# A change to a kernel

A Trainium2 kernel in raw Bass. Each change is traced through the code before it is run; then its result is given, and at the end why.

## The inputs

From the reference program:

~~~python
D_MODEL = 1024
BATCH = 1
SEQ = 256
DEPTH = 2
N_MIXERS = 2
N_RET_LAYERS = (DEPTH + 1) // 2
N_CONV_LAYERS = DEPTH // 2
RET_HEADS = D_MODEL // 256
RET_QK_DIM = D_MODEL // RET_HEADS
RET_V_DIM = 2 * D_MODEL // RET_HEADS
RET_CHUNK = 128
ROPE_BASE = 10000.0
CONV_WIDTH = 31
FF_DIM = 7 * D_MODEL // 2
N_EXPERTS = 8
TOP_K = 2
EPS = 1e-6
kernel_name = "hybrid_retention_conformer_moe"
_drawn_inputs = setup_inputs
def setup_inputs(seed: int = 0) -> dict:
    key = jax.random.key(seed)
    ks = jax.random.split(key, 20)
    f32 = jnp.float32
    D, F, E = D_MODEL, FF_DIM, N_EXPERTS
    ret_in = 2 * RET_HEADS * RET_QK_DIM + 2 * RET_HEADS * RET_V_DIM
    ret_v = RET_HEADS * RET_V_DIM
    def nrm(k, shape, fan_in):
        return jax.random.normal(k, shape, f32) * (fan_in ** -0.5)
    def gain(k, shape):
        return 1.0 + 0.02 * jax.random.normal(k, shape, f32)
    def bias(k, shape):
        return 0.02 * jax.random.normal(k, shape, f32)
    return {
        "x": jax.random.normal(ks[0], (BATCH, SEQ, D), f32),
        "positions": jnp.broadcast_to(jnp.arange(SEQ, dtype=jnp.int32)[None, :], (BATCH, SEQ)),
        "norm_mix_g": gain(ks[1], (DEPTH, D)),
        "norm_ffn_g": gain(ks[2], (DEPTH, D)),
        "final_norm_g": gain(ks[3], (D,)),
        "ret_w_in": nrm(ks[4], (N_RET_LAYERS, D, ret_in), D),
        "ret_w_out": nrm(ks[5], (N_RET_LAYERS, ret_v, D), ret_v),
        "conv_w_pw1": nrm(ks[6], (N_CONV_LAYERS, D, 2 * D), D),
        "conv_b_pw1": bias(ks[7], (N_CONV_LAYERS, 2 * D)),
        "conv_w_dw": nrm(ks[8], (N_CONV_LAYERS, CONV_WIDTH, D), CONV_WIDTH),
        "conv_b_dw": bias(ks[9], (N_CONV_LAYERS, D)),
        "conv_ln_g": gain(ks[10], (N_CONV_LAYERS, D)),
        "conv_ln_b": bias(ks[11], (N_CONV_LAYERS, D)),
        "conv_w_pw2": nrm(ks[12], (N_CONV_LAYERS, D, D), D),
        "conv_b_pw2": bias(ks[13], (N_CONV_LAYERS, D)),
        "ffn_w_gu": nrm(ks[14], (N_RET_LAYERS, D, 2 * F), D),
        "ffn_w_down": nrm(ks[15], (N_RET_LAYERS, F, D), F),
        "moe_w_router": nrm(ks[16], (N_CONV_LAYERS, D, E), D),
        "moe_w_gu": nrm(ks[17], (N_CONV_LAYERS, E, D, 2 * F), D),
        "moe_w_down": nrm(ks[18], (N_CONV_LAYERS, E, F, D), F),
    }
def setup_inputs(seed=0):
    import zlib
    import numpy as np
    out = dict(_drawn_inputs(seed))
    spreads = {}
    factors = {'final_norm_g': 9.07,
     'conv_b_pw1': 3.942,
     'conv_ln_g': 2.844,
     'conv_ln_b': 6.661,
     'conv_b_pw2': 4.827}
    for name, (base, spread) in spreads.items():
        noise = np.random.default_rng([zlib.crc32(name.encode()), seed]).standard_normal(out[name].shape)
        drawn = base * np.exp(spread * noise) if base else spread * noise
        out[name] = __import__('jax').numpy.asarray(drawn.astype(out[name].dtype))
    for name, factor in factors.items():
        out[name] = (out[name] * factor).astype(out[name].dtype)
    return out
~~~

## The kernel

This version passes the check below. Parts that the changes do not touch are left out, as marked.

~~~python
import numpy as np
import concourse.bass as bass
from concourse import mybir
from contextlib import ExitStack
SEQ, D, P = 256, 1024, 128
TILES = SEQ // P
HEADS, DQK, DV = 4, 256, 512
FF, NE = 3584, 8
TAPS = 31
EPS = 1e-6
BANK = 512
DC = D // P
RAW, SPLIT = 6, 3
BLK = 2048
STEPS = FF // BANK
STEP_BLOCKS = 6
B_OUT = 2 * (6 * D // BANK)
B_FFN = B_OUT + 2 * D // 256
B_PW1 = B_FFN + STEPS * STEP_BLOCKS
B_PW2 = B_PW1 + 8
B_MOE = B_PW2 + 4
# ... lines 22 to 25 left out
HALF = P // 2
VECTOR_CHUNKS = 5
# ... lines 28 to 33 stand in the diff
def trunk(nc, x, positions, norm_mix_g, norm_ffn_g, final_norm_g, ret_w_in, ret_w_out, conv_w_pw1,
          conv_b_pw1, conv_w_dw, conv_b_dw, conv_ln_g, conv_ln_b, conv_w_pw2, conv_b_pw2, ffn_w_gu,
# ... lines 36 to 39 left out
    with ctx:
        ctx.enter_context(nc.allow_non_contiguous_dma(reason="small vectors"))
        cursor = [(nc.sbuf_base + 63) // 64 * 64]
        def at(name, shape, dt, where=None):
            size = int(np.prod(shape[1:])) * 4
            off = cursor[0] if where is None else where
            if where is None:
                cursor[0] += (size + 63) // 64 * 64
            assert off + size <= nc.sbuf_usable_end, (name, off + size)
            return nc.alloc_sbuf_tensor_at(name, shape, dt, offset=off)
        raw = [at(f"raw{i}", [P, BLK], f32) for i in range(RAW)]
        whi = [at(f"whi{i}", [P, BLK], f32r) for i in range(SPLIT)]
        wlo = [at(f"wlo{i}", [P, BLK], f32r) for i in range(SPLIT)]
# ... lines 53 to 57 left out
        xh, xl, xmix = xx[:, :, :, 0:P], xx[:, :, :, P:2 * P], xx[:, :, :, HALF:HALF + P]
# ... lines 59 to 63 left out
        smallT = at("smallT", [P, 48], f32)
# ... lines 65 to 71 left out
        stage_at = cursor[0]
# ... lines 73 to 87 left out
        S = at("S", [P, 2, 384], f32, r_at + 8192)
# ... lines 89 to 110 left out
        warm = at("warm", [P, 2], f32, conv_at + 16384 + 9152 + 12288)
# ... lines 112 to 115 left out
        m_at = conv_at + 24576
# ... lines 117 to 141 left out
        token = at("token", [P, 3], f32, m_at + 21312)
        row_of = at("row_of", [P, NE, 2], i32, m_at + 21376)
        mark = at("mark", [P, TILES, NE], f32, m_at + 21632)
        twice = at("twice", [P, NE], f32, m_at + 21696)
        both = at("both", [P, TILES], f32, m_at + 21760)
        cell = at("cell", [P, 2, TILES], f32, m_at + 21824)
        second = at("second", [P, 2, TILES], f32, m_at + 21888)
        address = at("address", [P, 2, TILES], i32, m_at + 21952)
        doubled = at("doubled", [P, NE, 2], f32, m_at + 22016)
        low = at("low", [P, NE, 2], f32, m_at + 22080)
        folded = at("folded", [P, NE, 2], f32, m_at + 22144)
        xb0 = at("xb0", [P, DC, 2 * P], f32r, conv_at + 16384)
        xb1 = at("xb1", [P, DC, 2 * P], f32r, z_at)
        acc = at("acc", [P, D], f32, m_at + 12288)
        side_hid = at("side_hid", [P, TILES, BANK], f32, conv_at + 4096)
# ... lines 157 to 167 stand in the diff
        L = {n: sem(f"ld_{n}") for n in ("x0", "x1", "pos", "gain0", "gain1", "gain2", "gain3", "gain4", "mats", "ident",
                                         "freq", "decay", "small", "wdw", "bias2", "wr", "route")}
# ... lines 170 to 219 left out
        lnb_ps = sem("lnb_ps")
# ... lines 221 to 240 left out
        xeh_done = sem("xeh_done")
        xel_done = sem("xel_done")
# ... lines 243 to 288 left out
        DOWN_R = [[bank[2], bank[3]], [bank[4], bank[5]]]
        DOWN = [[bank[4], bank[5]], [bank[6], bank[7]]]
# ... lines 291 to 296 stand in the diff
        SCAT_MAIN = [bank[1], bank[4], bank[3], bank[5]]
        ROWS_MAIN = [bank[0], bank[2]]
# ... lines 299 to 308 left out
        block = ctx.enter_context(nc.Block())
        @block.sync
# ... lines 311 to 321 stand in the diff
                return w[bass.ds(row, 256), :].rearrange("(c p) n -> p c n", p=P)
            for n in range(12):
                for half in range(2):
                    load(2 * n + half, cols(ret_w_in[0], half, n * BANK))
                if n == 0:
                    sp.dma_start(posi[:, :], positions[0].rearrange("(t p) -> p t", p=P)).then_inc(L["pos"], 16)
                    sp.dma_start(freq[:, :], c_freq.partition_broadcast(P)).then_inc(L["freq"], 16)
                    for i, w in enumerate((conv_b_dw, conv_ln_g, conv_ln_b)):
                        sp.dma_start(small[i * DC:(i + 1) * DC, :], w[0].rearrange("(c p) -> c p", p=P)).then_inc(L["small"], 16)
                    sp.dma_start(small[3 * DC:5 * DC, :], conv_b_pw1[0].rearrange("(c p) -> c p", p=P)).then_inc(L["small"], 16)
                    sp.dma_start(small[5 * DC:6 * DC, :], norm_ffn_g[1].rearrange("(c p) -> c p", p=P)).then_inc(L["small"], 16)
                    sp.dma_start(wdw[:, :, :], conv_w_dw[0].rearrange("k (c p) -> (k c) p", p=P)
# ... lines 334 to 347 stand in the diff
                down(ffn_w_down[0], B_FFN + 8, i, i)
            down(ffn_w_down[0], B_PW1 - 2, STEPS - 1)
            for b in range(8):
                q, half = b // 2, b % 2
                sp.wait_ge(lo_done, B_PW1 + b - RAW + 1)
                slot_ = (B_PW1 + b) % RAW
                for g in range(2):
                    col = g * D + q * QUARTER
                    sp.dma_start(raw[slot_][:, :].rearrange("p (c g n) -> p c g n", c=4, g=2)[:, :, g, :],
                                 conv_w_pw1[0, half * 512:(half + 1) * 512, col:col + QUARTER]
                                 .rearrange("(c p) n -> p c n", p=P)).then_inc(arrived[slot_], 16)
            for r in range(4):
# ... lines 360 to 375 stand in the diff
            side_x = expert_at(SIDE)
            side_g, side_d = expert(moe_w_gu, side_x), expert(moe_w_down, side_x)
            def side_load(base, k, half, n, six):
                if k < 2:
                    load(base, cols(side_g, half, n * BANK + k * FF), six)
                else:
                    load(base, rows(side_d, n * BANK + half * 256), six)
            def mixed_steps(i, w, wg, wd):
                six, n = ROUND * i + 4 * w, 2 * i + w
                for k in range(3):
                    b = B_MAIN + 4 + MIXED * k
                    gu(wg, b, 3 * w + k + 1, six)
                    down(wd, b + 4, 3 * w + k, six)
# ... lines 389 to 407 left out
            for t in range(TILES):
                for h in range(2):
                    sp.wait_ge(z_done, 16 + 2 * t + h + 1)
                    cols = slice(h * BANK, (h + 1) * BANK)
                    sp.dma_start(out[0, t * P:(t + 1) * P, cols], z[:, t, cols]).then_inc(out_done, 16)
            sp.wait_ge(out_done, 64)
# ... lines 414 to 493 left out
        def _(act):
# ... lines 495 to 502 left out
            def squares(k, tiles=range(TILES)):
                for t in tiles:
                    if k == 0:
                        act.wait_ge(L[f"x{t}"], 16)
                        act.wait_ge(mhalf_set, 2)
                    else:
                        act.wait_ge(res_done, 2 * (k - 1 if k < 4 else k - 1 + NE) + t + 1)
# ... lines 510 to 522 stand in the diff
                        act.wait_ge(zT_done, 4 * k + 2 * t + q + 1)
                        nc.scalar.activation(xh[:, 4 * q:4 * q + 4, t, :],
                                             bank[2 * t + q][:, :].rearrange("p (c n) -> p c n", c=4),
                                             ACT.Copy).then_inc(xh_done, 1)
# ... lines 527 to 541 left out
            for n in range(1, 12):
                hi(2 * n)
                hi(2 * n + 1)
                if n == 1:
                    act.wait_ge(small_ps, 1)
                    nc.scalar.activation(smallT[:, :], bank[4][:, 256:304], ACT.Copy).then_inc(small_sb, 1)
                    nc.scalar.activation(wdwT[:, :], bank[4][:, 0:248], ACT.Copy).then_inc(small_sb, 1)
# ... lines 549 to 556 left out
            for h in range(HEADS):
                act.wait_ge(qkT_done, 2 * h + 1)
                nc.scalar.activation(qT[:, 2 * h:2 * h + 2, :], bank[QKT[2 * h]][:, :].rearrange("p (c n) -> p c n", c=2),
                                     ACT.Copy).then_inc(qTc, 1)
# ... lines 561 to 566 left out
            def oTh_evac(h):
                for t in range(TILES):
                    act.wait_ge(oT_ps, 2 * h + t + 1)
                    nc.scalar.activation(oTh[:, 4 * h:4 * h + 4, t * P:(t + 1) * P],
                                         bank[6 + t][:, :].rearrange("p (c n) -> p c n", c=4), ACT.Copy).then_inc(oTh_done, 1)
# ... lines 572 to 644 left out
            def gate_sigmoid(q):
                act.wait_ge(pe_done, B_PW1 + 2 * q + 2)
                for m in range(2):
                    c = 2 * q + m
                    nc.scalar.activation(sig[:, c % 4, :], bank[pw1_bank(q) + 2 + m][:, 0:SEQ], ACT.Sigmoid,
                                         bias=smallT[:, 4 * DC + c:4 * DC + c + 1]).then_inc(sig_done, 1)
# ... lines 651 to 664 left out
            def tap_out(c):
                act.wait_ge(tap_done, taps_to(c))
                nc.scalar.activation(y[:, c, :], bank[c][:, 0:SEQ], ACT.Identity,
                                     bias=smallT[:, c:c + 1]).then_inc(y_pe, 1)
# ... lines 669 to 673 left out
            for m in range(8, len(PE_TAPS)):
                build(m)
                c, k = PE_TAPS[m]
                if k == 10 and c < 7:
                    hi(B_PW2 + c - VECTOR_CHUNKS + 1)
# ... lines 679 to 681 left out
            nc.scalar.activation(warm[:, 0:1], smallT[:, 0:1], ACT.Silu)
# ... lines 683 to 685 left out
            for t in range(TILES):
                act.wait_ge(lnr_done, 1)
                nc.scalar.activation(diag[:, t, :], ident, ACT.Copy, scale=lnv[:, 1, t:t + 1]).then_inc(lnd_done, 1)
            for c in range(DC):
                act.wait_ge(yn_done, c + 1)
                own(nc.scalar.activation(y[:, c, :], y[:, c, :], ACT.Silu, bias=smallT[:, 2 * DC + c:2 * DC + c + 1],
                                         scale=smallT[:, DC + c:DC + c + 1]))
# ... lines 693 to 698 stand in the diff
                act.wait_ge(zT_done, 12 + 2 * t + 1)
                nc.scalar.activation(hT32[:, 0:4, t * P:(t + 1) * P],
                                     bank[2 * t][:, :].rearrange("p (c n) -> p c n", c=4), ACT.Copy).then_inc(hT32_done, 1)
            squares(3, (1,))
            for t in range(TILES):
                act.wait_ge(lgT_ps, t + 1)
                nc.scalar.activation(lgT[:, t * P:(t + 1) * P], bank[4 + t][0:NE, 0:P], ACT.Copy).then_inc(lgT_done, 1)
            for t in range(TILES):
                act.wait_ge(z_done, 12 + 2 * t + 2)
# ... lines 708 to 715 stand in the diff
                    nc.scalar.activation(xh[:, 4 * q:4 * q + 4, 0, :], banks[q][:, :].rearrange("p (c n) -> p c n", c=4),
                                         ACT.Copy).then_inc(xeh_done, 1)
            def xh_gathered2(n):
                act.wait_ge(gather2_ps, n + 1)
                for q in range(2):
                    last = nc.scalar.activation(xh[:, 4 * q:4 * q + 4, 1, :],
                                                bank[2 + q][:, :].rearrange("p (c n) -> p c n", c=4), ACT.Copy)
                last.then_inc(xeh2_done, 1)
            def ohT_evac(e, tiles):
                act.wait_ge(ohT_ps, e + 1)
                nc.scalar.activation(onehotT[:, 0:tiles, :],
                                     bank[6][:, 0:tiles * SEQ].rearrange("p (s n) -> p s n", s=tiles),
                                     ACT.Copy).then_inc(ohT_done, 1)
            def y_hi(used):
                act.wait_ge(pe_done, used)
                for n in range(2):
                    nc.scalar.activation(yh[:, 0, n * BANK:(n + 1) * BANK], DOWN[0][n][:, :], ACT.Copy).then_inc(yh_done, 1)
            def y_hi2(used):
                act.wait_ge(pe_done, used)
                for n in range(2):
                    last = nc.scalar.activation(yh[:, 1, n * BANK:(n + 1) * BANK], DOWN[1][n][:, :], ACT.Copy)
                last.then_inc(y2h_done, 1)
            def expert(e, tiles):
                six, done = STEPS * e, STEPS * e + STEPS
                with act.If(e > 0):
# ... lines 741 to 748 stand in the diff
                ohT_evac(e, tiles)
                with act.Fori(0, STEPS - 1) as i:
# ... lines 751 to 759 left out
            def gate_out(s, before):
# ... lines 761 to 763 left out
                nc.scalar.activation(gate_in, bank[0][:, :], ACT.Copy).then_inc(silu_done, 1)
            def up_out(before):
                act.wait_ge(pe_done, before)
                nc.scalar.activation(up_in, bank[2][:, :], ACT.Copy).then_inc(hid_done, 1)
            def gate_silu(s):
                act.wait_ge(hT_ps, 2 * s + 1)
                nc.scalar.activation(gateT, bank[0][:, 0:2 * P].rearrange("p (c n) -> p c n", c=4),
                                     ACT.Silu).then_inc(silu_done, 1)
            def hidT_hi(s):
                act.wait_ge(hid_done, 2 * s)
                nc.scalar.activation(hT[:, :, 0, HALF:P], hidT, ACT.Copy).then_inc(hTh_done, 1)
            def expert_few(e):
# ... lines 776 to 783 stand in the diff
                up_out(B_MOE + 4 + 6 * six)
                gate_silu(done)
                ohT_evac(e, 1)
                with act.Fori(0, STEPS - 1) as i:
# ... lines 788 to 798 left out
            def side_gates_out(before):
                act.wait_ge(pe_done, before)
                nc.scalar.activation(side_hid[:, 1, :], SIDE_BANKS[1][:, :], ACT.Copy).then_inc(gate1_out, 1)
                nc.scalar.activation(side_hid[:, 0, :], SIDE_BANKS[0][:, :], ACT.Silu)
            def side_gate_silu(n):
                act.wait_ge(gate1_ps, n)
                nc.scalar.activation(side_hid[:, 1, :], SIDE_BANKS[1][:, :], ACT.Silu).then_inc(side_silu_done, 1)
# ... lines 806 to 864 left out
            def side_y_hi():
                act.wait_ge(side_done, 1)
                act.wait_ge(tile1_free, 2 * MAINS)
                for n in range(2):
                    nc.scalar.activation(yh[:, 0, n * BANK:(n + 1) * BANK], SIDE_DOWN[0][n][:, :], ACT.Copy).then_inc(yh_done, 1)
                nc.scalar.activation(yh[:, 1, :], acc[:, :], ACT.Copy).then_inc(side_yh_done, 1)
            def last_round(kind):
# ... lines 872 to 876 left out
                with act.Fori(1, 3) as j:
                    plain_step(s + 4 + j, kind, six + j)
                hidden_hi(s + STEPS, kind)
# ... lines 880 to 886 stand in the diff
                nc.scalar.activation(z[:, t, :], z[:, t, :], ACT.Copy, scale=rstd[:, t:t + 1]).then_inc(zn_done, 1)
            act.wait_ge(zn_done, 2)
# ... lines 889 to 894 stand in the diff
                    expert_few(e)
                with act.Else():
# ... lines 897 to 920 left out
            nc.scalar.activation(onehotT[:, 0, :], bank[5][:, 0:SEQ], ACT.Copy).then_inc(ohT_done, 1)
            act.wait_ge(side_ohT_ps, 1)
            nc.scalar.activation(side_onehotT[:, :, :], bank[4][:, :].rearrange("p (s n) -> p s n", s=2),
                                 ACT.Copy).then_inc(side_ohT_done, 1)
            act.wait_ge(side_gather_ps, 1)
            for q in range(4):
                for t, xb in enumerate((xb0, xb1)):
                    nc.scalar.activation(xb[:, 2 * q:2 * q + 2, 0:P], SIDE_ROWS[q][:, :, t, :],
                                         ACT.Copy).then_inc(side_xh_done, 1)
# ... lines 930 to 954 left out
        @block.vector
        def _(dve):
            seq = [0]
            def own(ins):
# ... lines 959 to 967 stand in the diff
                nc.vector.tensor_scalar(ms[:, t:t + 1], ss[:, t:t + 1], 1.0 / D, EPS, ALU.mult, ALU.add).then_inc(ms_done, 1)
            def normalise(k, t, halves=(0, 1)):
                dve.wait_ge(L[f"gain{k}"], 16)
                dve.wait_ge(rstd_done, 2 * k + t + 1)
                for h in halves:
                    cols = slice(h * BANK, (h + 1) * BANK)
                    nc.vector.scalar_tensor_tensor(z[:, t, cols], res[:, t, cols], rstd[:, t:t + 1],
                                                   gains[:, k % 2, cols], ALU.mult, ALU.mult).then_inc(z_done, 1)
# ... lines 976 to 981 left out
            def xl_evac(k, tiles=range(TILES)):
                for t in tiles:
                    for q in range(2):
                        dve.wait_ge(xh_done, 4 * k + 2 * t + q + 1)
                        nc.vector.tensor_tensor(xl[:, 4 * q:4 * q + 4, t, :],
                                                bank[2 * t + q][:, :].rearrange("p (c n) -> p c n", c=4),
                                                xh[:, 4 * q:4 * q + 4, t, :].bitcast(f32),
                                                ALU.subtract).then_inc(xl_done, 1)
            def normalise_first(t):
                dve.wait_ge(gain_ps, 1)
                dve.wait_ge(rstd_done, t + 1)
                for h in range(2):
                    cols = slice(h * BANK, (h + 1) * BANK)
# ... lines 995 to 1025 left out
            def rope(n):
# ... lines 1027 to 1029 left out
                for t in range(TILES):
                    src = bank[2 * (n % 3) + t][:, :].rearrange("p (a d) -> p a d", a=4)
# ... lines 1032 to 1062 left out
            def head(h):
# ... lines 1064 to 1072 left out
                for t in range(TILES):
                    m = 2 * h + t
                    nc.vector.scalar_tensor_tensor(o[:, h, t, :], bank[OB[h] + t][:, :], mv[:, m, 0:1], sg[:, h, t, :],
                                                   ALU.subtract, ALU.mult).then_inc(o_free, 1)
            def oTl_evac(h):
                for t in range(TILES):
                    dve.wait_ge(oTh_done, 2 * h + t + 1)
                    nc.vector.tensor_tensor(oTl[:, 4 * h:4 * h + 4, t * P:(t + 1) * P],
                                            bank[6 + t][:, :].rearrange("p (c n) -> p c n", c=4),
                                            oTh[:, 4 * h:4 * h + 4, t * P:(t + 1) * P].bitcast(f32),
                                            ALU.subtract).then_inc(oTl_done, 1)
# ... lines 1084 to 1102 left out
            def residual(n, used, banks=DOWN):
                for t in range(TILES):
# ... lines 1105 to 1108 left out
                    for h in range(2):
                        cols = slice(h * BANK, (h + 1) * BANK)
# ... lines 1111 to 1117 left out
            def add_banks(t, banks):
                for h in range(2):
                    cols = slice(h * BANK, (h + 1) * BANK)
                    last = nc.vector.tensor_tensor(res[:, t, cols], banks[t][h][:, :], res[:, t, cols], ALU.add)
                last.then_inc(res_done, 1)
            def times_gain(k, t):
                dve.wait_ge(L[f"gain{k}"], 16)
                dve.wait_ge(res_done, 2 * k - 1 + t)
                for h in range(2):
                    cols = slice(h * BANK, (h + 1) * BANK)
                    nc.vector.tensor_tensor(z[:, t, cols], res[:, t, cols], gains[:, k % 2, cols], ALU.mult).then_inc(z_done, 1)
# ... lines 1129 to 1165 left out
            def vl(c):
                dve.wait_ge(vh_done, c + 1)
                nc.vector.tensor_tensor(xl[:, c, :, :], y[:, c, :].rearrange("p (t n) -> p t n", t=TILES),
                                        xh[:, c, :, :].bitcast(f32), ALU.subtract).then_inc(vl_done, 1)
# ... lines 1170 to 1254 left out
            for c in range(DC):
                nc.vector.tensor_tensor(y[:, c, :], y[:, c, :], bank[0][:, 0:SEQ], ALU.subtract).then_inc(yc_done, 1)
# ... lines 1257 to 1260 left out
            dve.wait_ge(lnb_ps, 1)
            for c in range(DC):
# ... lines 1263 to 1265 left out
                if c in (4, 6):
                    lo(B_PW2 + c // 2 - 1)
            for c in range(DC - 2, DC):
                vl(c)
            lo(B_PW2 + 3)
            dve.wait_ge(L["bias2"], 16)
            for t in range(TILES):
# ... lines 1273 to 1278 stand in the diff
            add_banks(1, DOWN)
            mean_square(3, 0)
# ... lines 1281 to 1338 left out
            for t in range(TILES):
                dve.wait_ge(zh_done, t + 1)
                nc.vector.scalar_tensor_tensor(zl[:, t, :], z[:, t, :], rstd[:, t:t + 1], zh[:, t, :].bitcast(f32),
                                               ALU.mult, ALU.subtract).then_inc(zl_done, 1)
            first_onehot(1).then_inc(onehot_done, 1)
            count = bank[5][:, 2 * NE:3 * NE]
            nc.vector.tensor_copy(rk[:, 6, 0, :], count)
            nc.vector.tensor_copy(rk[:, 6, 1, :], iota[:, 0:NE])
# ... lines 1347 to 1352 stand in the diff
            tied = w64[:, 0, 1, :].rearrange("p (a b) -> p a b", a=NE)
            nc.vector.tensor_tensor(more, of_f, of_e, ALU.is_gt)
# ... lines 1355 to 1360 left out
            def in_order(dst, src, rows):
                picked = w64[:, :, :, :].rearrange("p i t (a b) -> p (i t) a b", a=NE)[:, 0:rows]
                own(nc.vector.tensor_tensor(picked, src.unsqueeze(2).to_broadcast([P, rows, NE, NE]),
                                            perm[:, :, :].unsqueeze(1).to_broadcast([P, rows, NE, NE]), ALU.mult))
# ... lines 1365 to 1389 left out
            def shares():
# ... lines 1391 to 1393 left out
                own(nc.vector.reciprocal(tot[:, 2:2 + TILES], tot[:, 0:TILES]))
                for t in range(TILES):
# ... lines 1396 to 1406 stand in the diff
                    last = nc.vector.tensor_tensor(xl[:, 4 * q:4 * q + 4, 1, :],
                                                   bank[2 + q][:, :].rearrange("p (c n) -> p c n", c=4),
                                                   xh[:, 4 * q:4 * q + 4, 1, :].bitcast(f32), ALU.subtract)
                last.then_inc(xel2_done, 1)
            def y_lo(e):
                for n in range(2):
                    dve.wait_ge(yh_done, 2 * e + n + 1)
                    cols = slice(n * BANK, (n + 1) * BANK)
                    nc.vector.tensor_tensor(yl[:, 0, cols], DOWN[0][n][:, :], yh[:, 0, cols].bitcast(f32),
                                            ALU.subtract).then_inc(yl_done, 1)
            def y_lo2(n2):
                dve.wait_ge(y2h_done, n2 + 1)
                for n in range(2):
                    cols = slice(n * BANK, (n + 1) * BANK)
                    last = nc.vector.tensor_tensor(yl[:, 1, cols], DOWN[1][n][:, :], yh[:, 1, cols].bitcast(f32), ALU.subtract)
                last.then_inc(y2l_done, 1)
            def accumulate(e, banks=SCAT, share_at=None, halves=(0, 1)):
                for n in halves:
                    dve.wait_ge(scat_ps, 2 * e + n + 1)
                    for t in range(TILES):
                        cols = slice(n * BANK, (n + 1) * BANK)
                        last = nc.vector.scalar_tensor_tensor(res[:, t, cols], banks[2 * t + n][:, :],
                                                              comb[:, t, bass.ds(e if share_at is None else share_at, 1)],
                                                              res[:, t, cols],
# ... lines 1431 to 1434 left out
            def expert(e, tiles):
                six, done = STEPS * e, STEPS * e + STEPS
                with dve.If(e > 0):
# ... lines 1438 to 1446 stand in the diff
                lo(B_MOE + 5, six)
                with dve.Fori(0, STEPS - 1) as i:
# ... lines 1449 to 1460 left out
            def hidT_lo(s):
                dve.wait_ge(hTh_done, s)
                nc.vector.tensor_tensor(hT[:, :, 0, P:P + HALF], hidT, hT[:, :, 0, HALF:P].bitcast(f32),
                                        ALU.subtract).then_inc(hTl_done, 1)
            def expert_few(e):
# ... lines 1466 to 1474 stand in the diff
                lo(B_MOE + 5, six)
                with dve.Fori(0, STEPS - 1) as i:
# ... lines 1477 to 1503 left out
            def side_sum(n):
                dve.wait_ge(tile1_done, n)
                for h in range(2):
                    cols = slice(h * BANK, (h + 1) * BANK)
# ... lines 1508 to 1553 left out
            def side_y_lo():
                for n in range(2):
                    dve.wait_ge(yh_done, 2 * SIDE + n + 1)
                    cols = slice(n * BANK, (n + 1) * BANK)
                    nc.vector.tensor_tensor(yl[:, 0, cols], SIDE_DOWN[0][n][:, :], yh[:, 0, cols].bitcast(f32),
                                            ALU.subtract).then_inc(yl_done, 1)
                dve.wait_ge(side_yh_done, 1)
                nc.vector.tensor_tensor(yl[:, 1, :], acc[:, :], yh[:, 1, :].bitcast(f32), ALU.subtract).then_inc(side_yl_done, 1)
# ... lines 1562 to 1570 left out
            def row_addresses():
# ... lines 1572 to 1582 left out
                own(nc.vector.tensor_tensor(cell[:, 1, :], both[:, :], cell[:, 0, :], ALU.subtract))
                own(nc.vector.tensor_scalar(second[:, :, :], cell[:, :, :], 2.0 * NE * (P + 1) + 0.5, 1.0 - 2.0 * NE * P,
                                            ALU.is_gt, ALU.mult))
                for t in range(TILES):
# ... lines 1587 to 1597 stand in the diff
                need = need_of(dve, e)
                with dve.If(need < 1):
# ... lines 1600 to 1606 left out
                xl_gathered(e + 1)
# ... lines 1608 to 1657 left out
        def _(pe):
# ... lines 1659 to 1672 left out
            def columns(base, acc, half, ready=None, tiles=TILES, six=0):
                pe.wait_ge(hi_done, base + 1 + 6 * six)
                for t in range(tiles):
# ... lines 1676 to 1678 left out
                    if t == 0:
                        pe.wait_ge(lo_done, base + 1 + 6 * six)
                    last = columns_lo(base, acc[t], half, t, FULL)
                last.then_inc(pe_done, 1)
            def rows(base, ah, al, first_chunk, start, stop, six=0, banks=DOWN):
                pe.wait_ge(hi_done, base + 1 + 6 * six)
                slot_ = base % SPLIT
                for t in range(TILES):
                    for c in range(2):
                        kc = first_chunk + c
                        for n in range(2):
                            wh = whi[slot_][:, c * D + n * BANK:c * D + (n + 1) * BANK]
                            nc.tensor.matmul(banks[t][n][:, :], ah[:, kc, t, :], wh, start=start and c == 0, stop=False)
                            nc.tensor.matmul(banks[t][n][:, :], al[:, kc, t, :], wh, start=False, stop=False)
                    if t == 0:
                        pe.wait_ge(lo_done, base + 1 + 6 * six)
                    for c in range(2):
                        for n in range(2):
                            wl = wlo[slot_][:, c * D + n * BANK:c * D + (n + 1) * BANK]
                            last = nc.tensor.matmul(banks[t][n][:, :], ah[:, first_chunk + c, t, :], wl,
                                                    start=False, stop=stop and c == 1)
                    if stop and t == 0:
                        last.then_inc(half_down, 1)
                last.then_inc(pe_done, 1)
            def nothing(dst):
                return nc.tensor.matmul(dst[:, 0:4], zeros[:, 0:P], zeros[:, 0:4], start=False, stop=True)
            def block_columns(base, dst, half, t, kind, six):
                columns_hi(base, dst, half, t, kind)
                pe.wait_ge(lo_done, base + 1 + 6 * six)
                return columns_lo(base, dst, half, t, kind)
            def expert_gates(base, half, need, six):
                pe.wait_ge(hi_done, base + 1 + 6 * six)
# ... lines 1711 to 1716 left out
            def expert_ups(base, half, need, six):
                pe.wait_ge(hi_done, base + 1 + 6 * six)
# ... lines 1719 to 1745 left out
            def block_rows(base, first_chunk, stop, t, kind, six, down=DOWN, start=False, hid_T=hT):
                rows_hi(base, first_chunk, t, kind, down, start, hid_T)
                pe.wait_ge(lo_done, base + 1 + 6 * six)
                return rows_lo(base, first_chunk, stop, t, kind, down, hid_T)
            def expert_rows(base, first_chunk, stop, need, six):
                pe.wait_ge(hi_done, base + 1 + 6 * six)
# ... lines 1752 to 1869 left out
            def chunk_turn(t, kind, banks=bank[2:4], of=hid):
                for c in range(4):
                    dst, src = banks[t][:, c * P:(c + 1) * P], of[:, t, c * P:(c + 1) * P]
# ... lines 1873 to 1932 left out
            def channels(q, half):
                base = B_PW1 + 2 * q + half
                acc = [bank[pw1_bank(q) + m][:, 0:SEQ].rearrange("p (t n) -> p t n", t=TILES) for m in range(4)]
                pe.wait_ge(hi_done, base + 1)
# ... lines 1937 to 1948 left out
                pe.wait_ge(lo_done, base + 1)
# ... lines 1950 to 1991 left out
            last.then_inc(lnb_ps, 1)
            for r in range(4):
                base = B_PW2 + r
                pe.wait_ge(hi_done, base + 1)
# ... lines 1996 to 2004 left out
                pe.wait_ge(lo_done, base + 1)
# ... lines 2006 to 2088 left out
            def scatter(e, tiles, banks=SCAT, back=onehotT, halves=(0, 1)):
                for n in halves:
                    cols = slice(n * BANK, (n + 1) * BANK)
# ... lines 2092 to 2104 left out
            def gates_first(tile, six, rows_ready=None):
                for half in range(2):
                    if rows_ready is not None:
                        pe.wait_ge(xel_done, rows_ready + half)
                    pe.wait_ge(hi_done, B_MOE + half + 1 + 6 * six)
# ... lines 2110 to 2335 left out
def constants():
# ... lines 2337 to 2345 left out
    half = DQK // 2
# ... lines 2347 to 2351 left out
        same = np.where(rel >= 0, np.exp(np.maximum(rel, 0) * lg[h]), 0.0)
# ... lines 2353 to 2355 left out
    first = np.where(e == 0, 1000, 0)
# ... lines 2357 to 2375 left out
~~~

## The check

Each version is built for the chip and then run in the instruction-level simulator with its race detector on. The run must end, and the outputs must be finite and agree with the reference within bounds. A version can fail by a data race, a semaphore race, a deadlock, NaN or inf, wrong values, a read of memory that it has not written, or a refusal by the build. The simulator fills memory that was never written with NaN and refuses most reads of bytes that still belong to an earlier tile.

## Change 1, to the kernel above

~~~diff
--- before.py
+++ after.py
@@ -28,6 +28,7 @@
 QUARTER = D // 4
 SOLO, MAINS, SIDE = 3, 4, 7
 B_MAIN = B_MOE + SOLO * MOE_BLOCKS
+ASIDE = (B_MOE + 1, B_MOE + 2, B_MOE + 3)
 S_MAIN = STEPS + SOLO * STEPS
 MIXED = 8
 ROUND = STEPS + 2
@@ -157,11 +158,14 @@
         side_hT = at("side_hT", [P, 4, TILES, 2 * P], f32r, conv_at + 8192)
         side_onehot = at("side_onehot", [P, TILES, 2 * P], f32r, gains_at + 4096)
         side_onehotT = at("side_onehotT", [P, 2, SEQ], f32r, gains_at + 6144)
+        aside = [at("aside0", [P, BLK], f32, stage_at + 8192), at("aside1", [P, BLK], f32, m_at + 960),
+                 at("aside2", [P, BLK], f32, stage_at)]
         X = [xx[:, :, 0, :], xx[:, :, 1, :], xb0, xb1]
         bank = [ctx.enter_context(nc.psum_tensor(f"bank{i}", [P, BANK], f32)) for i in range(8)]
         def sem(name):
             return ctx.enter_context(nc.semaphore(name))
         arrived = [sem(f"arrived{i}") for i in range(RAW)]
+        aside_in = [sem(f"aside_in{i}") for i in range(len(ASIDE))]
         hi_done = sem("hi_done")
         lo_done = sem("lo_done")
         pe_done = sem("pe_done")
@@ -291,6 +295,15 @@
         PE_TAPS = [(c, k) for c in range(VECTOR_CHUNKS, DC) for k in range(TAPS)]
         def pw1_bank(q):
             return 4 * ((q + 1) % 2)
+        def ring_position(block):
+            return block if block < ASIDE[0] else block - len(ASIDE)
+        def before_in_ring(block):
+            p = ring_position(block) - RAW
+            return p if p < ASIDE[0] else p + len(ASIDE)
+        def raw_of(block, first=False):
+            if first and block in ASIDE:
+                return aside[ASIDE.index(block)]
+            return raw[ring_position(block) % RAW]
         def taps_to(chunk):
             return sum(c <= chunk for c, k in PE_TAPS)
         SCAT = bank[4:8]
@@ -311,11 +324,17 @@
         def _(sp):
             for t in range(TILES):
                 sp.dma_start(res[:, t, :], x[0, t * P:(t + 1) * P, :]).then_inc(L[f"x{t}"], 16)
-            def load(base, src, six=0):
-                if base >= RAW:
-                    sp.wait_ge(lo_done, base - RAW + 1 + 6 * six)
-                dst = raw[base % RAW][:, :].rearrange("p (c n) -> p c n", c=src.shape[1])
-                sp.dma_start(dst, src).then_inc(arrived[base % RAW], 16)
+            def load(base, src, six=0, first=False):
+                if first and base in ASIDE:
+                    if base == ASIDE[0]:
+                        sp.wait_ge(lnb_ps, 1)
+                    landed = aside_in[ASIDE.index(base)]
+                else:
+                    if base >= RAW:
+                        sp.wait_ge(lo_done, (before_in_ring(base) if first else base - RAW) + 1 + 6 * six)
+                    landed = arrived[ring_position(base) % RAW]
+                dst = raw_of(base, first)[:, :].rearrange("p (c n) -> p c n", c=src.shape[1])
+                sp.dma_start(dst, src).then_inc(landed, 16)
             def cols(w, half, col):
                 return w[half * 512:(half + 1) * 512, bass.ds(col, BANK)].rearrange("(c p) n -> p c n", p=P)
             def rows(w, row):
@@ -334,14 +353,14 @@
                                  .rearrange("(a r) p -> r a p", a=2)).then_inc(L["wdw"], 16)
             for r in range(8):
                 load(B_OUT + r, rows(ret_w_out[0], r * 256))
-            def gu(w, base, s, six=0):
+            def gu(w, base, s, six=0, first=False):
                 for half in range(2):
-                    load(base + half, cols(w, half, s * BANK), six)
+                    load(base + half, cols(w, half, s * BANK), six, first)
                 for half in range(2):
-                    load(base + 2 + half, cols(w, half, s * BANK + FF), six)
-            def down(w, base, s, six=0):
+                    load(base + 2 + half, cols(w, half, s * BANK + FF), six, first)
+            def down(w, base, s, six=0, first=False):
                 for r in range(2):
-                    load(base + r, rows(w, s * BANK + r * 256), six)
+                    load(base + r, rows(w, s * BANK + r * 256), six, first)
             gu(ffn_w_gu[0], B_FFN, 0)
             with sp.Fori(0, STEPS - 1) as i:
                 gu(ffn_w_gu[0], B_FFN + 4, i + 1, i)
@@ -360,16 +379,19 @@
                 load(B_PW2 + r, rows(conv_w_pw2[0], r * 256))
             def expert(w, e):
                 return w[0, bass.ds(e, 1), :, :].rearrange("a k n -> (a k) n")
-            def solo(x, e):
+            def solo(x, e, first=False):
                 wg, wd = expert(moe_w_gu, x), expert(moe_w_down, x)
-                gu(wg, B_MOE, 0, STEPS * e)
-                with sp.Fori(0, STEPS - 1) as i:
+                gu(wg, B_MOE, 0, STEPS * e, first)
+                if first:
+                    gu(wg, B_MOE + 4, 1, 0, True)
+                    down(wd, B_MOE + 8, 0, 0, True)
+                with sp.Fori(1 if first else 0, STEPS - 1) as i:
                     gu(wg, B_MOE + 4, i + 1, STEPS * e + i)
                     down(wd, B_MOE + 8, i, STEPS * e + i)
                 down(wd, B_MOE + 40, STEPS - 1, STEPS * e)
             def expert_at(place):
                 return sp.value_load(plan[0:1, 2, bass.ds(place, 1)], min_val=0, max_val=NE - 1)
-            solo(0, 0)
+            solo(0, 0, True)
             sp.wait_ge(order_done, 1)
             with sp.Fori(1, SOLO) as e:
                 solo(expert_at(e), e)
@@ -510,13 +532,17 @@
                     dst = unread[:, t, :] if k == 1 else unread3[:, t, :] if k == 3 else z[:, t, :]
                     nc.scalar.activation(dst, res[:, t, :], ACT.Square, accum_out=ss[:, t:t + 1]).then_inc(ss_done, 1)
             def transfers(base):
-                split_in_two = sum(b <= base and b % RAW == base % RAW for b in range(B_PW1, B_PW2))
-                return base // RAW + 1 + split_in_two
-            def hi(base, six=0):
-                act.wait_ge(arrived[base % RAW], 16 * transfers(base) + 16 * six)
+                p = ring_position(base)
+                split_in_two = sum(b <= p and b % RAW == p % RAW for b in range(B_PW1, B_PW2))
+                return p // RAW + 1 + split_in_two
+            def hi(base, six=0, first=False):
+                if first and base in ASIDE:
+                    act.wait_ge(aside_in[ASIDE.index(base)], 16)
+                else:
+                    act.wait_ge(arrived[ring_position(base) % RAW], 16 * transfers(base) + 16 * six)
                 if base >= SPLIT:
                     act.wait_ge(pe_done, base - SPLIT + 1 + 6 * six)
-                nc.scalar.activation(whi[base % SPLIT][:, :], raw[base % RAW][:, :], ACT.Copy).then_inc(hi_done, 1)
+                nc.scalar.activation(whi[base % SPLIT][:, :], raw_of(base, first)[:, :], ACT.Copy).then_inc(hi_done, 1)
             def xh_evac(k, tiles=range(TILES)):
                 for t in tiles:
                     for q in range(2):
@@ -693,6 +719,7 @@
                 nc.scalar.activation(xh[:, c, :, :], y[:, c, :].rearrange("p (t n) -> p t n", t=TILES), ACT.Copy).then_inc(vh_done, 1)
             hi(B_PW2 + 3)
             hi(B_MOE)
+            hi(B_MOE + 1, first=True)
             for t in range(TILES):
                 if t == 0:
                     squares(3, (0,))
@@ -708,8 +735,10 @@
                 act.wait_ge(rstd_done, 6 + t + 1)
                 nc.scalar.activation(zh[:, t, :], z[:, t, :], ACT.Copy, scale=rstd[:, t:t + 1]).then_inc(zh_done, 1)
             nc.scalar.activation(identr[:, :], ident, ACT.Copy).then_inc(zh_done, 1)
+            hi(B_MOE + 2, first=True)
             act.wait_ge(lg_max, 1)
             nc.scalar.activation(rk[:, 0, :, :], rk[:, 7, :, :], ACT.Exp).then_inc(ex_done, 1)
+            nc.scalar.activation(warm[:, 0:1], smallT[:, 0:1], ACT.Silu)
             def xh_gathered(e, banks=bank):
                 for q in range(2):
                     act.wait_ge(gather_ps, 2 * e + q + 1)
@@ -741,8 +770,9 @@
                     y_hi(B_MOE + 6 * six)
                 if tiles == 2:
                     xh_gathered2(wide_before(act, e))
-                hi(B_MOE + 2, six)
-                hi(B_MOE + 3, six)
+                with act.If(e > 0):
+                    hi(B_MOE + 2, six)
+                    hi(B_MOE + 3, six)
                 silu(done, B_MOE + 2 + 6 * six, tiles)
                 hi(B_MOE + 4, six)
                 hi(B_MOE + 5, six)
@@ -776,8 +806,8 @@
                 six, done = STEPS * e, STEPS * e + STEPS
                 with act.If(e > 0):
                     y_hi(B_MOE + 6 * six)
-                hi(B_MOE + 2, six)
-                hi(B_MOE + 3, six)
+                    hi(B_MOE + 2, six)
+                    hi(B_MOE + 3, six)
                 gate_out(done, B_MOE + 2 + 6 * six)
                 hi(B_MOE + 4, six)
                 hi(B_MOE + 5, six)
@@ -880,7 +910,6 @@
             def main_onehotT_out(i):
                 act.wait_ge(ohT_ps, i + SOLO + 1)
                 nc.scalar.activation(onehotT[:, 0, :], bank[3][:, 0:SEQ], ACT.Copy).then_inc(ohT_done, 1)
-            hi(B_MOE + 1)
             xh_gathered(0)
             act.wait_ge(zl_done, 2)
             for t in range(TILES):
@@ -889,6 +918,7 @@
             for t in range(TILES):
                 act.dma_start(z_rows[t * P:(t + 1) * P, :], z[:, t, :]).then_inc(z_stored, 16)
             act.wait_ge(plan_done, 1)
+            hi(B_MOE + 3, first=True)
             with act.Fori(0, SOLO) as e:
                 need = need_of(act, e)
                 with act.If(need < 1):
@@ -959,9 +989,9 @@
                 seq[0] += 1
                 ins.then_inc(dve_seq, 1)
                 dve.wait_ge(dve_seq, seq[0])
-            def lo(base, six=0):
+            def lo(base, six=0, first=False):
                 dve.wait_ge(hi_done, base + 1 + 6 * six)
-                nc.vector.tensor_tensor(wlo[base % SPLIT][:, :], raw[base % RAW][:, :],
+                nc.vector.tensor_tensor(wlo[base % SPLIT][:, :], raw_of(base, first)[:, :],
                                         whi[base % SPLIT][:, :].bitcast(f32), ALU.subtract).then_inc(lo_done, 1)
             def mean_square(k, t):
                 dve.wait_ge(ss_done, 2 * k + t + 1)
@@ -1273,6 +1303,7 @@
                 last = nc.vector.tensor_tensor(res[:, t, :], res[:, t, :], bias2[:, :], ALU.add)
             own(last)
             lo(B_MOE)
+            lo(B_MOE + 1, first=True)
             dve.wait_ge(half_down, 3)
             add_banks(0, DOWN)
             dve.wait_ge(pe_done, B_MOE)
@@ -1347,6 +1378,13 @@
             own(nc.vector.tensor_tensor(planf[:, 5, :], count, route[:, 64:64 + NE], ALU.add))
             own(nc.vector.tensor_tensor(planf[:, 0, 0:1], planf[:, 0, 0:1], planf[:, 1, 0:1], ALU.add))
             nc.vector.tensor_tensor(plan[:, 0, 1:2], planf[:, 0, 0:1], planf[:, 2, 0:1], ALU.add).then_inc(plan_done, 1)
+            lo(B_MOE + 2, first=True)
+            def xl_gathered(e, banks=bank):
+                for q in range(2):
+                    dve.wait_ge(xeh_done, 2 * e + q + 1)
+                    nc.vector.tensor_tensor(xl[:, 4 * q:4 * q + 4, 0, :], banks[q][:, :].rearrange("p (c n) -> p c n", c=4),
+                                                   xh[:, 4 * q:4 * q + 4, 0, :].bitcast(f32), ALU.subtract).then_inc(xel_done, 1)
+            xl_gathered(0)
             of_e = planf[:, 5, :].unsqueeze(2).to_broadcast([P, NE, NE])
             of_f = planf[:, 5, :].unsqueeze(1).to_broadcast([P, NE, NE])
             more = w64[:, 0, 0, :].rearrange("p (a b) -> p a b", a=NE)
@@ -1396,11 +1434,6 @@
                     last = nc.vector.tensor_scalar(rk[:, 3, t, :], rk[:, 3, t, :], tot[:, 2 + t:3 + t], None, ALU.mult)
                 own(last)
                 in_order(comb[:, :, 1:NE + 1], rk[:, 3, :, :], 2)
-            def xl_gathered(e, banks=bank):
-                for q in range(2):
-                    dve.wait_ge(xeh_done, 2 * e + q + 1)
-                    nc.vector.tensor_tensor(xl[:, 4 * q:4 * q + 4, 0, :], banks[q][:, :].rearrange("p (c n) -> p c n", c=4),
-                                                   xh[:, 4 * q:4 * q + 4, 0, :].bitcast(f32), ALU.subtract).then_inc(xel_done, 1)
             def xl_gathered2(n):
                 dve.wait_ge(xeh2_done, n + 1)
                 for q in range(2):
@@ -1438,9 +1471,9 @@
                     y_lo(e)
                 if tiles == 2:
                     xl_gathered2(wide_before(dve, e))
-                lo(B_MOE + 2, six)
-                lo(B_MOE + 3, six)
                 with dve.If(e > 0):
+                    lo(B_MOE + 2, six)
+                    lo(B_MOE + 3, six)
                     accumulate(e)
                 hidden(done, B_MOE + 4 + 6 * six, tiles)
                 lo(B_MOE + 4, six)
@@ -1466,9 +1499,8 @@
                 six, done = STEPS * e, STEPS * e + STEPS
                 with dve.If(e > 0):
                     y_lo(e)
-                lo(B_MOE + 2, six)
-                lo(B_MOE + 3, six)
-                with dve.If(e > 0):
+                    lo(B_MOE + 2, six)
+                    lo(B_MOE + 3, six)
                     accumulate(e)
                 lo(B_MOE + 4, six)
                 hidT_product(done)
@@ -1587,11 +1619,10 @@
                     nc.vector.tensor_scalar(token[:, t:t + 1], token[:, 2:3], -1.0, P * (t + 1) - 1.0, ALU.mult, ALU.add)
                 nc.vector.scalar_tensor_tensor(address[:, :, :], cell[:, :, :], -2.0 * NE - 1, second[:, :, :], ALU.add,
                                                ALU.add).then_inc(address_done, 1)
-            xl_gathered(0)
-            lo(B_MOE + 1)
             later_slots()
             later_plan()
             shares()
+            lo(B_MOE + 3, first=True)
             row_addresses()
             dve.wait_ge(plan_done, 1)
             with dve.Fori(0, SOLO) as e:
~~~

### Trace

1. Hunks in order.
- Constants: `ASIDE` is three blocks from `B_MOE + 1`.
- Buffers and semaphores: `aside0/1/2` of 8192 bytes per partition at `stage_at + 8192`, `m_at + 960` and `stage_at`; semaphores `aside_in0..2`.
- Helpers: `ring_position`, `before_in_ring`, `raw_of`.
- SP: `load`, `gu`, `down` and `solo` take `first`; `solo(0, 0, True)` peels trip 0.
- ACT: `transfers` and `hi` use the ring position. The e = 0 `hi` of +1, +2 and +3 move before the loop, and one warm Silu is added.
- ACT experts: `hi` of +2 and +3 go under `If(e > 0)`.
- DVE: `lo` takes `first`; the e = 0 `lo` calls and `xl_gathered(0)` move earlier; the expert `lo` calls go under `If(e > 0)`.

2. Numbers. `B_OUT` = 2·12 = 24. `B_FFN` = 24 + 8 = 32. `B_PW1` = 32 + 42 = 74. `B_PW2` = 82. `B_MOE` = 86. `ASIDE` = (87, 88, 89). Each solo expert advances `six` by STEPS = 7, so virtual block = base + 6·six, and expert 1 starts at virtual block 128.

3. First trip of the ring. Block 86 goes to slot 86 % 6 = 2 and waits `lo_done` ≥ 81. Blocks 87 to 89 go aside. Block 90 has position 87, slot 3, and its predecessor is position 81, block 81; it waits 82. Block 91 waits 83, 92 waits 84, 93 waits 85, 94 waits 86. Block 95 has position 92, slot 2, predecessor 86, and waits 87. Each wait names the last reader of its slot, so this trip is sound.

4. Middle trips. `Fori(1, 6)` at i = 1 loads base 90 with six = 1, which is virtual block 96. It waits 90 - 6 + 1 + 6 = 91, so block 90, the last user of slot 3, has been split. At i = 5 the bases 90..95 give virtual blocks 120..125 in slots 3, 4, 5, 0, 1, 2. Base 95 gives 125 in `raw[2]`. The tail bases 126 and 127 have positions 123 and 124, slots 3 and 4. By the ring, the next free slot is 5.

5. Is the arrival count right here? For base 95, p = 92, so `transfers` gives 15 + 1 + 2 (blocks 74 and 80 were split) = 18. At six = 5 the wait is 16·23. Slot 2 had 15 + 2 = 17 transfers through block 86, then six loads of base 95, which makes 23. It agrees.

6. Turn of the expert. `with sp.Fori(1, SOLO) as e: solo(expert_at(e), e)` calls `gu(wg, B_MOE, 0, STEPS * e, first)` with base 86 and six = 7. Is the ring position shifted for that base? `return block if block < ASIDE[0] else block - len(ASIDE)` compares the base, 86 < 87, and does not see `six`. Position 86 gives slot 2, not the slot 5 of virtual block 128. The destination is `raw[2]`.

7. What guards that load? `first` is False, so it waits `lo_done` ≥ base - RAW + 1 + 6·six = 86 - 6 + 1 + 42 = 123. That says block 122 has been split. Block 122 is base 92, which now lives in slot 5. `raw[2]` holds block 125, whose last reader is `lo(95, 5)`, and only `lo_done` ≥ 126 covers it.

8. Could something else order it? SP's waits for blocks 126 and 127 are 121 and 122 (126 - 6 + 1 and 127 - 6 + 1), both lower. `order_done` concerns the plan and says nothing about block 125. `expert_at` only reads `plan`. ACT's split of 125 waits `pe_done` ≥ 125 - 3 + 1 = 123, so block 122's matmuls must have finished, and those matmuls wait for `lo_done` 123. The read of block 125 by `hi` therefore always starts after the moment that releases SP. No edge makes SP wait for that read, nor for the landing of block 125's DMA. The Trainium skill's DMA page says two DMAs on one queue are not ordered in their writes and that only the completion semaphore orders them. This is an unordered DMA write against ACT and DVE reads of `raw[2]`, on every schedule.

9. The semaphore side. Load 128 increments `arrived[2]` too, the 24th transfer, while ACT's wait for 16·23 may be pending. The same DMA page warns against two in-flight DMAs sharing one semaphore. This is a second fault from the same line.

10. Further on. Base 89 with six = 7 has position 86, again slot 2, and waits `lo_done` ≥ 126, with block 128 possibly unread. Its `hi` waits 16·(17 + 7) = 16·24, which block 128's own transfer meets. Slot 5: base 92 waits 16·(16 + 7) = 16·23, but its transfers are 15 through position 83, six in expert 0 and one now, 22 in all. The next load there waits for `lo_done` 135, which cannot come. A hang would follow if the run got that far.

11. Remaining places. `aside` overlays `stage_at` and `m_at + 960`; the first aside load waits `lnb_ps` ≥ 1 and the other two follow in SP order. What occupies those bytes is in left-out lines, so overlap with staging or routing data cannot be closed. `aside1` ends at `m_at + 9152`, below `acc` at `m_at + 12288`. The operands are fp32 in SBUF for ACT and DVE, legal. `hi` keeps the order 86, 87, 88, 89, 90, and `lo` keeps the same order, so the counts of `hi_done` and `lo_done` for e = 0 stay aligned. `hi(88)` waits `pe_done` ≥ 86 and `hi(89)` waits 87; block 86's first gate matmuls stand in lines partly left out.

12. Weighing. The turn to expert 1 is wrong in the printed `ring_position` and `load` lines, whatever the hidden consumers use. First met is SP's DMA into `raw[2]` while block 125 is still due to be read, a data race. The shared `arrived[2]` count and the later hang rank behind it. The forecast is a data race on `raw[2]`.

Verdict before the run: it passes the check (chance of passing: 4 in 100).

### Result

The version failed with a data race.

~~~text
RaceCondition: Single-core race (core 0)
WRITE(raw2_51) without proper synchronization with prior op WRITE(raw2_51) that updates arrived2 to 368, but this WRITE only waited on arrived2 >= 352. Both are SDMA packets (numbered per (queue, engine) ring, over the whole run, in the order their producers registered them): prior is packets on HWDGE queue of SP (qSPDynamicHW) engines 0,1,2,3,4,5,6,7,8,9,10,11,12,13,14,15 (#143 on engine 0); current is packets on HWDGE queue of SP (qSPDynamicHW) engines 0,1,2,3,4,5,6,7,8,9,10,11,12,13,14,15 (#146 on engine 0): same ring (engine 0), but no packet from #143 up to (not including) #146 carries DM [cut]
Prior Instruction I-409 :  SP DMACopy out=[dt.float32@raw2_51_set:[[2048, 128], [1024, 2], [1, 1024]], R64[SP_bcreg0_lo:SP_bcreg0_hi]] in=[dt.float32@in_moe_w_down_set:R[SP_tmp_407][[1024, 128], [131072, 2], [1, 1024]], R64[SP_bcreg0_lo:SP_bcreg0_hi]] queue=qSPDynamicHW mode=Copy oob_is_err=True cce_op=AluOpType.bypass single_packet=False ant_dge_precooked=True  update:S[arrived2]+=16
Current Instruction I-448 :  SP DMACopy out=[dt.float32@raw2_51_set:[[2048, 128], [512, 4], [1, 512]], R64[SP_bcreg0_lo:SP_bcreg0_hi]] in=[dt.float32@in_moe_w_gu_set:R[SP_tmp_446][[7168, 128], [917504, 4], [1, 512]], R64[SP_bcreg0_lo:SP_bcreg0_hi]] queue=qSPDynamicHW mode=Copy oob_is_err=True cce_op=AluOpType.bypass single_packet=False ant_dge_precooked=True  update:S[arrived2]+=16
~~~

## Trying a fix

Steps 6 to 9 of the trace found it. Prior I-409 is base 95 at six = 5, the 23rd transfer into `raw2` (368 = 16·23); current I-448 is base 86 at six = 7, covered only to 352. A later base 86 needs position 83, slot 5; loader and splitters must share that mapping.

~~~diff
--- before.py
+++ after.py
@@ -296,13 +296,14 @@
         def pw1_bank(q):
             return 4 * ((q + 1) % 2)
-        def ring_position(block):
-            return block if block < ASIDE[0] else block - len(ASIDE)
+        def ring_position(block, six=0):
+            later = block == B_MOE and not (isinstance(six, int) and six == 0)
+            return block if block < ASIDE[0] and not later else block - len(ASIDE)
         def before_in_ring(block):
             p = ring_position(block) - RAW
             return p if p < ASIDE[0] else p + len(ASIDE)
-        def raw_of(block, first=False):
+        def raw_of(block, first=False, six=0):
             if first and block in ASIDE:
                 return aside[ASIDE.index(block)]
-            return raw[ring_position(block) % RAW]
+            return raw[ring_position(block, six) % RAW]
         def taps_to(chunk):
             return sum(c <= chunk for c, k in PE_TAPS)
@@ -333,6 +334,6 @@
                     if base >= RAW:
                         sp.wait_ge(lo_done, (before_in_ring(base) if first else base - RAW) + 1 + 6 * six)
-                    landed = arrived[ring_position(base) % RAW]
-                dst = raw_of(base, first)[:, :].rearrange("p (c n) -> p c n", c=src.shape[1])
+                    landed = arrived[ring_position(base, six) % RAW]
+                dst = raw_of(base, first, six)[:, :].rearrange("p (c n) -> p c n", c=src.shape[1])
                 sp.dma_start(dst, src).then_inc(landed, 16)
             def cols(w, half, col):
@@ -532,6 +533,6 @@
                     dst = unread[:, t, :] if k == 1 else unread3[:, t, :] if k == 3 else z[:, t, :]
                     nc.scalar.activation(dst, res[:, t, :], ACT.Square, accum_out=ss[:, t:t + 1]).then_inc(ss_done, 1)
-            def transfers(base):
-                p = ring_position(base)
+            def transfers(base, six=0):
+                p = ring_position(base, six)
                 split_in_two = sum(b <= p and b % RAW == p % RAW for b in range(B_PW1, B_PW2))
                 return p // RAW + 1 + split_in_two
@@ -540,8 +541,8 @@
                     act.wait_ge(aside_in[ASIDE.index(base)], 16)
                 else:
-                    act.wait_ge(arrived[ring_position(base) % RAW], 16 * transfers(base) + 16 * six)
+                    act.wait_ge(arrived[ring_position(base, six) % RAW], 16 * transfers(base, six) + 16 * six)
                 if base >= SPLIT:
                     act.wait_ge(pe_done, base - SPLIT + 1 + 6 * six)
-                nc.scalar.activation(whi[base % SPLIT][:, :], raw_of(base, first)[:, :], ACT.Copy).then_inc(hi_done, 1)
+                nc.scalar.activation(whi[base % SPLIT][:, :], raw_of(base, first, six)[:, :], ACT.Copy).then_inc(hi_done, 1)
             def xh_evac(k, tiles=range(TILES)):
                 for t in tiles:
@@ -992,5 +993,5 @@
             def lo(base, six=0, first=False):
                 dve.wait_ge(hi_done, base + 1 + 6 * six)
-                nc.vector.tensor_tensor(wlo[base % SPLIT][:, :], raw_of(base, first)[:, :],
+                nc.vector.tensor_tensor(wlo[base % SPLIT][:, :], raw_of(base, first, six)[:, :],
                                         whi[base % SPLIT][:, :].bitcast(f32), ALU.subtract).then_inc(lo_done, 1)
             def mean_square(k, t):
~~~

Virtual block 128 now goes to slot 5, where `lo_done` ≥ 123 covers block 122. Its arrival wait is 15 + 7 = 22 transfers, which matches; base 89 at six = 7 is then the 24th in slot 2. The first block 86 keeps slot 2, and no memory is added. Left-out consumers likely use `hi` and `lo`, under either base spelling. The remaining risk is an overlay or order fault that the first stop hid. Chance of passing: 82 in 100.

The patched version passed the check.

The run confirms that loader and splitters agree with the new mapping wherever this check exercises it, the left-out callers, a guess in the forecast, included. It tests no hunk alone, and the patched version was not run on a chip. The patch cures the fault: a later base 86 has slot, count and wait agreeing, with no wait added. The aside buffers, the earlier splits and the peeled trip all stay, and the printed code shows no other place to mend.

## Why change 1 failed

The rule comes from the message and the Trainium skill's DMA page: one ring does not order the writes of two DMAs, and only the full completion count shows that the first has landed. Before the change the slot was `base % RAW`. An expert's 42 blocks are a multiple of six, so a reused base met its own slot, and wait 123 covered block 122, then the last block in slot 2. A chip would be harmed too, since weights not yet split can be overwritten.

The trace in hindsight. The line "Verdict before the run: it passes the check" is false, and it contradicts both its own 4 in 100 and step 12. The forecast of step 12, a data race on `raw[2]`, matches the result. Steps 2 to 7 recount correctly. Step 1 is wrong on one point: `hi(B_MOE + 1)` already stood before the expert loop, just ahead of `xh_gathered(0)`, and only moves earlier.

The flaw is one of emphasis. Step 12 puts first "SP's DMA into `raw[2]` while block 125 is still due to be read", whereas the checker named the write against block 125's write. Step 8 had that pair only in passing: "nor for the landing of block 125's DMA". The 352 could be had beforehand from `hi` of block 119, 16·(18 + 4), against 16·23 for block 125.

Step 9's shared count on `arrived[2]` and step 10's two faults, base 89 sharing slot 2 with a possibly unread block 128 and slot 5 one transfer short at 22 of 23, recount correctly, but the failing run stopped before it could show them. The patched version has none of them: base 86 supplies slot 5's 22nd transfer and base 92 its 23rd.

To carry over. When blocks are taken out of a slot ring whose block names are reused with an offset, check the turn from one use to the next: every reused name, those that come before the removed blocks included, must map to the slot whose last block its wait covers.
